# A change to a kernel

A Trainium2 kernel in raw Bass. Each change is traced through the code before it is run; then its result is given, and at the end why.

## The inputs

From the reference program:

~~~python
D_MODEL = 1024
BATCH = 1
SEQ = 512
DEPTH = 2
N_EVEN = (DEPTH + 1) // 2
N_ODD = DEPTH // 2
ALPHA = (2 * DEPTH) ** 0.25
BETA = (8 * DEPTH) ** -0.25
LN_EPS = 1e-5
MLSTM_HEADS = 4
RET_HEADS = 4
HEAD_DIM = D_MODEL // 8
MLSTM_W = MLSTM_HEADS * HEAD_DIM
RET_W = RET_HEADS * HEAD_DIM
CHUNK = 128
CONV_WIDTH = 4
IN0_SPLITS = (MLSTM_W, 2 * MLSTM_W, 3 * MLSTM_W, 4 * MLSTM_W,
              4 * MLSTM_W + MLSTM_HEADS, 4 * MLSTM_W + 2 * MLSTM_HEADS,
              4 * MLSTM_W + 2 * MLSTM_HEADS + RET_W,
              4 * MLSTM_W + 2 * MLSTM_HEADS + 2 * RET_W,
              4 * MLSTM_W + 2 * MLSTM_HEADS + 3 * RET_W)
IN0_COLS = 4 * MLSTM_W + 2 * MLSTM_HEADS + 4 * RET_W
DIL_HEADS = 8
DIL_DH = D_MODEL // 16
DIL_W = DIL_HEADS * DIL_DH
DIL_CONFIGS = ((128, 1), (512, 4), (2048, 16))
IN1_COLS = len(DIL_CONFIGS) * 3 * DIL_W
N_EXPERTS = 32
N_GROUPS = 4
EXPERTS_PER_GROUP = N_EXPERTS // N_GROUPS
TOP_K = 2
D_EXPERT = D_MODEL // 4
MOE_BLOCK = 128
def setup_inputs(seed: int = 0) -> dict:
    key = jax.random.key(seed)
    ks = jax.random.split(key, 18)
    f32 = jnp.float32
    def nrm(k, shape, scale):
        return jax.random.normal(k, shape, f32) * scale
    return {
        "x": nrm(ks[0], (BATCH, SEQ, D_MODEL), 1.0),
        "w_in_even": nrm(ks[1], (N_EVEN, D_MODEL, IN0_COLS), D_MODEL ** -0.5),
        "i_bias": nrm(ks[2], (N_EVEN, MLSTM_HEADS), 0.1),
        "f_bias": jnp.linspace(3.0, 6.0, MLSTM_HEADS)[None] + nrm(ks[3], (N_EVEN, MLSTM_HEADS), 0.1),
        "conv_w": nrm(ks[4], (N_EVEN, CONV_WIDTH, 2 * MLSTM_W), CONV_WIDTH ** -0.5),
        "conv_b": nrm(ks[5], (N_EVEN, 2 * MLSTM_W), 0.02),
        "mlstm_norm_g": 1.0 + nrm(ks[6], (N_EVEN, MLSTM_W), 0.02),
        "ret_norm_g": 1.0 + nrm(ks[7], (N_EVEN, RET_W), 0.02),
        "w_out_even": nrm(ks[8], (N_EVEN, MLSTM_W + RET_W, D_MODEL), (MLSTM_W + RET_W) ** -0.5 * BETA),
        "w_in_odd": nrm(ks[9], (N_ODD, D_MODEL, IN1_COLS), D_MODEL ** -0.5),
        "w_out_odd": nrm(ks[10], (N_ODD, DIL_W, D_MODEL), DIL_W ** -0.5 * BETA),
        "router_w": nrm(ks[11], (D_MODEL, N_EXPERTS), D_MODEL ** -0.5),
        "router_bias": nrm(ks[12], (N_EXPERTS,), 0.01),
        "w_gate": nrm(ks[13], (DEPTH, N_EXPERTS, D_MODEL, D_EXPERT), D_MODEL ** -0.5),
        "w_up": nrm(ks[14], (DEPTH, N_EXPERTS, D_MODEL, D_EXPERT), D_MODEL ** -0.5),
        "w_down": nrm(ks[15], (DEPTH, N_EXPERTS, D_EXPERT, D_MODEL), D_EXPERT ** -0.5 * BETA),
        "ln_g": 1.0 + nrm(ks[16], (DEPTH, 2, D_MODEL), 0.02),
        "ln_b": nrm(ks[17], (DEPTH, 2, D_MODEL), 0.02),
    }
def setup_inputs(seed=0):
    import zlib
    import numpy as np
    out = dict(_drawn_inputs(seed))
    spreads = {}
    factors = {'i_bias': 200.0, 'conv_b': 3.12, 'ret_norm_g': 3.468}
    for name, (base, spread) in spreads.items():
        noise = np.random.default_rng([zlib.crc32(name.encode()), seed]).standard_normal(out[name].shape)
        drawn = base * np.exp(spread * noise) if base else spread * noise
        out[name] = __import__('jax').numpy.asarray(drawn.astype(out[name].dtype))
    for name, factor in factors.items():
        out[name] = (out[name] * factor).astype(out[name].dtype)
    return out
~~~

## The kernel

This version passes the check below. Parts that the changes do not touch are left out, as marked.

~~~python
import concourse.bass as bass
from concourse import mybir
from contextlib import ExitStack, contextmanager
class Count:
    def __init__(self, eng, name="count"):
        self.eng, self.reg = eng, eng.alloc_register(name)
    def wait(self, sem, value, met):
        self.eng.reg_mov(self.reg, value)
        value = self.eng.snap(self.reg)
        self.eng.wait_ge(met, 1)
        self.eng.wait_ge(sem, value)
class Order:
    def __init__(self, eng, sem, count=None):
        self.eng, self.sem, self.n, self.loop = eng, sem, 0, None
        self.count = count or Count(eng)
    def __call__(self, ins, plain=False):
        self.n += 1
        ins.then_inc(self.sem, 1)
        value = self.n if self.loop is None else self.loop + self.n
        if plain:
            self.count.wait(self.sem, value, self.sem)
        else:
            self.eng.wait_ge(self.sem, value)
    @contextmanager
    def rolled(self, i, per_iter, iters):
        start = self.n
        self.loop, self.n = i * per_iter + start, 0
        yield
        assert self.n == per_iter, f"{self.n} links per iteration, not {per_iter}"
        self.loop, self.n = None, start + per_iter * iters
def trunk(nc, x, w_in_even, i_bias, f_bias, conv_w, conv_b, mlstm_norm_g, ret_norm_g, w_out_even,
# ... lines 32 to 35 left out
    ds = bass.ds
    P = 128
    T, D = x.shape[1], x.shape[2]
    NT, KT = T // P, D // P
    HD = D // 8
    NH = 4
    VW = HD + 1
    DH = D // 16
    E, EG = w_gate.shape[1], 8
    F = w_gate.shape[3]
    B = 64
    NBLK = 48
    NPAIR = NBLK // 2
    NCOL = NPAIR + 4
    EMPTY = 4096
# ... lines 51 to 55 left out
    OFF = (0, 512, 896, 1152)
# ... lines 57 to 61 left out
    with ctx:
        KB = 1024
        BASE = 20 * KB
        class Zone:
            def __init__(self, start, size):
                self.at, self.end = start, start + size
            def take(self, name, shape, dt):
                n = 1
                for s in shape[1:]:
                    n *= s
                n *= 2 if dt == bf16 else 4
                t = nc.alloc_sbuf_tensor_at(name, shape, dt, offset=self.at)
                self.at += (n + 31) // 32 * 32
                assert self.at <= self.end, name
                return t
# ... lines 77 to 81 left out
        before = const.take("before", [P, P], bf16)
        ones_bf = const.take("ones_bf", [P, P], bf16)
        rw = const.take("rw", [P, KT, E], f32)
# ... lines 85 to 88 left out
        lgam = const.take("lgam", [P, NH], f32)
# ... lines 90 to 92 left out
        sel4 = const.take("sel4", [4, NH, P], f32)
        cwr = Zone(const.at, 4 * KB).take("cwr", [5, D], f32)
# ... lines 95 to 97 left out
        rstd = const.take("rstd", [P, 8], f32)
        nmr = const.take("nmr", [P, 8], f32)
        nwt = const.take("nwt", [P, 8], f32)
        one = const.take("one", [P, 1], f32)
        h = Zone(BASE + 18 * KB, 16 * KB).take("h", [P, NT, D], f32)
        XZ = BASE + 34 * KB
        z = Zone(XZ, 32 * KB)
        xt_hi = z.take("xt_hi", [P, KT, T], f32r)
# ... lines 106 to 112 stand in the diff
        z = Zone(XZ, 32 * KB)
        qz = [z.take(f"qz{i}", [P, 3, T], f32) for i in range(2)]
        sc = [z.take(f"sc{i}", [P, NT, 256], f32) for i in range(2)]
        ptt = [z.take(f"ptt{i}", [P, NT, 256], f32) for i in range(2)]
        bh = [z.take(f"bh{i}", [P, 2, 256], f32) for i in range(2)]
        z = Zone(XZ, 32 * KB)
        ht = z.take("ht", [P, KT, T], f32)
        z = Zone(XZ, 32 * KB)
        h_lo = z.take("h_lo", [P, NT, D], f32r)
        h_hi = z.take("h_hi", [P, NT, D], f32r)
# ... lines 123 to 128 stand in the diff
        qk = z.take("qk", [P, 2, 2, NH, T], f32)
        v = z.take("v", [P, 2, NT, NH, VW], f32)
        pads = Zone(z.at, 8 * KB)
        wif_hi = pads.take("wif_hi", [P, KT, P], f32r)
        wif_lo = pads.take("wif_lo", [P, KT, P], f32r)
        og = z.take("og", [P, 2, NT, NH * HD], f32)
        mb = z.take("mb", [P, NH, T], f32)
# ... lines 136 to 139 left out
        gn = z.take("gn", [P, 2, NH * HD], f32)
# ... lines 141 to 143 left out
        z = Zone(R + 48 * KB, 90 * KB)
# ... lines 145 to 161 left out
        aoh = z.take("aoh", [P, 8, P], f32)
        bv = z.take("bv", [P, 8, 2 * NCOL], f32)
# ... lines 164 to 179 left out
        pick = z.take("pick", [P, NT, 2 * P], f32r)
        pick0 = z.take("pick0", [P, NT, P], f32)
# ... lines 182 to 196 left out
        ni = z.take("ni", [1, 3], i32)
# ... lines 198 to 201 left out
        eq = z.take("eq", [P, 8, NCOL], f32)
        td = z.take("td", [P, NCOL], i32)
        gt = z.take("gt", [P, NCOL], f32)
# ... lines 205 to 209 left out
        bank = [ctx.enter_context(nc.psum_tensor(f"bank{i}", [P, 512], f32)) for i in range(8)]
# ... lines 211 to 215 left out
        x_in, gate_in, cw_in, gb_in, gn_in, rw_in = (sem(s) for s in
# ... lines 217 to 221 left out
        w_hi, w_lo = sem("w_hi_ready"), sem("w_lo_ready")
# ... lines 223 to 233 left out
        ks_ready, s_ready, d_ready, pt_ready, o_ready = (sem(s) for s in
# ... lines 235 to 240 left out
        pick_ready, pick_o = ([sem(f"{s}{l}") for l in range(2)] for s in ("pick_ready", "pick_order"))
        rt_ps, rt_sb, lg_ps, aff_ready = (sem(s) for s in
            ("router_xt_in_psum", "router_xt_ready", "logits_in_psum", "affinities_ready"))
        oh_ready, cnt_ps, blk_ready, ab_ready, tb_ps, tb_ready = (sem(s) for s in
# ... lines 245 to 265 left out
        first_right, reloaded = sem("first_weights_right"), [sem(f"first_weights_reloaded{l}") for l in range(2)]
        xe, xo = w_in_even[0], w_in_odd[0]
        woe, woo = w_out_even[0], w_out_odd[0]
        U_WOUT, U_ODD, U_ODDV, U_WOUT2 = 16, 20, 32, 38
# ... lines 270 to 279 left out
        def _(sp):
            sp.dma_start(h[:, :, :], x[0].rearrange("(t p) d -> p t d", p=P)).then_inc(x_in, 16)
            def load_unit(u, slot, w, row0, col):
                sp.wait_ge(w_lo, u + 1)
                sp.dma_start(raw[slot][:, :, :], unit_src(w, row0, col)).then_inc(raw_in[slot], 16)
            def load_ln(n):
                for t in (2, 3) if n else ():
                    wait_ln(sp, n - 1, t)
# ... lines 288 to 290 left out
            def load_gate_up(l, par, experts, done):
                for b, e in enumerate(experts):
                    for i, w in enumerate((w_gate, w_up)):
                        sp.dma_start(wgu[:, par, b, i, :, :].rearrange("p k f -> p (k f)"),
                                     w[l][ds(e, 1)].rearrange("a (p k) f -> p (a k f)", p=P)).then_inc(done, 16)
            def load_down(l, par, experts, done):
                for b, e in enumerate(experts):
                    sp.dma_start(wd[:, par, b, :, :].rearrange("p k n -> p (k n)"),
                                 w_down[l][ds(e, 1)].rearrange("a (p k) n -> p (a k n)", p=P)).then_inc(done, 16)
# ... lines 300 to 305 left out
            def expert_weights(l):
                sp.wait_ge(blk_ready, l + 1)
                iters = sp.value_load(ni[0:1, 1:2], min_val=1, max_val=NBLK // 4)
# ... lines 309 to 311 left out
                with sp.If(wrong > 0):
                    for par in range(2):
                        sp.wait_ge(wgu_in[l][par], 64)
                        sp.wait_ge(wd_in[l][par], 32)
# ... lines 316 to 319 left out
                    sp.wait_ge(reloaded[l], 12 * 16)
                sp.sem_inc(first_right, 1)
                with sp.Fori(1, iters) as it:
                    e = [block_experts(4 * it + 2 * par) for par in range(2)]
                    for par in range(2):
                        sp.wait_ge(gu_done[l], 2 * it + par + 1)
                        load_gate_up(l, par, e[par], wgu_in[l][par])
                    for par in range(2):
                        sp.wait_ge(dn_done[l], 2 * it + par + 1)
                        load_down(l, par, e[par], wd_in[l][par])
            def load_y(l):
                sp.wait_ge(moe_done[l], 1)
                for t in range(NT):
                    sp.dma_start(y2[t][:, :], y_rows[l][2 * t * P:2 * (t + 1) * P, :]
                                 .rearrange("(p c) d -> p (c d)", c=2)).then_inc(y2_in[t], 16)
            with sp.Fori(0, 2) as j:
                for i in range(4):
                    for half in range(2):
# ... lines 338 to 346 stand in the diff
            load_ln(1)
            expert_weights(0)
            load_y(0)
            with sp.Fori(0, 3) as g:
                for i in range(2):
                    for half in range(2):
                        load_unit(4 * g + (U_ODD + 2 * i + half), half, xo, half * 4 * P,
                                  ds(g * (3 * C) + i * C, C))
# ... lines 355 to 362 left out
            for hp in range(4):
                sp.wait_ge(oe_ready, 4 * hp + 4 + 2)
                sp.dma_start(farv[:, :, 2 * DH * hp:2 * DH * (hp + 1)],
                             q3[:, 1, hp, :].rearrange("p (a c) -> p a c", a=NT)).then_inc(far_out, 16)
            sp.dma_start(farv[:, :, 8 * DH:8 * DH + 8], ms[:, 1, :, :]).then_inc(far_out, 16)
            sp.dma_start(farv[:, :, 8 * DH + 8:], dn[:, 1, :, :]).then_inc(far_out, 16)
            sp.wait_ge(far_out, 6 * 16)
            fart = far.rearrange("(t p) c -> p t c", p=P)
            sp.dma_start(me[:, :, :], fart[:, :, 8 * DH:]).then_inc(far_in, 16)
            sp.dma_start(q3[:, 2, :, :], fart[:, :, 0:8 * DH]).then_inc(far_in, 16)
            sp.wait_ge(yo_ready, 4)
            early_down(1)
            sp.wait_ge(unit_done, U_WOUT2 + 2 + 2)
# ... lines 376 to 379 left out
            for t in range(NT):
                wait_ln(sp, 3, t)
                sp.dma_start(out[0, t * P:(t + 1) * P, :], h[:, t, :]).then_inc(out_stored, 16)
            sp.wait_ge(out_stored, 16 * NT)
        @block.gpsimd
        def _(pool):
# ... lines 386 to 453 left out
            pool.tensor_tensor(og[:, 1, :, :], og[:, 1, :, :],
                               gn[:, 1:2, :].to_broadcast([P, NT, NH * HD]), ALU.mult).then_inc(og_ready, 1)
            pool.wait_ge(og_ready, 1)
            def masked_m(pair):
                for par in range(2):
# ... lines 459 to 461 left out
                    pool.tensor_tensor(
                        mbd[par][:, :, :], mb[:, n - NH, :].rearrange("p (j t) -> p j t", t=P),
                        mask[:, None, :].to_broadcast([P, NT, P]), ALU.add).then_inc(mbd_ready, 1)
            def head_gain(pair):
                for par in range(2):
# ... lines 467 to 469 left out
                    dst = og[:, branch, :, hd * HD:(hd + 1) * HD]
                    other = dst if branch else gn[:, 0:1, hd * HD:(hd + 1) * HD].to_broadcast([P, NT, HD])
                    pool.tensor_tensor(dst, hm[par][:, :, :], other, ALU.mult).then_inc(y_done, 1)
# ... lines 473 to 479 left out
            def ln_shift(n):
                pool.wait_ge(ln_in, 32 * (n + 1))
                for t in (0, 2):
                    pool.wait_ge(ln_scaled, 2 * n + t // 2 + 1)
                    pool.tensor_tensor(h[:, t, :], h[:, t, :], lngb[:, 1, :], ALU.add).then_inc(ln_out[0], 1)
            def dispatch(l):
# ... lines 486 to 494 left out
                pool.wait_ge(lg_ps, l + 1)
# ... lines 496 to 498 left out
                pool.wait_ge(tb_ready, l + 1)
# ... lines 500 to 502 left out
                iters = pool.value_load(ni[0:1, 1:2], min_val=1, max_val=NBLK // 4)
                with pool.Fori(0, iters) as it, moved.rolled(it, 2, 0):
                    for par in range(2):
# ... lines 506 to 508 left out
                        link.count.wait(y_out[l][par], 16 * it + 16, consts)
                        moved(pool.tensor_copy(sidx[par][:, :], td[:, ds(col, 1)]), plain=True)
                        scatter(par, yt[par][:, :])
                for par in range(2):
                    link.count.wait(y_out[l][par], 16 * iters + 16, consts)
# ... lines 514 to 522 left out
            def stage_q(hp, par):
# ... lines 524 to 528 left out
                else:
                    link.count.wait(qz_ready, 2 * hp + (par + 1), consts)
# ... lines 531 to 536 left out
            with pool.Fori(1, 4) as hp:
                for par in range(2):
                    pool.wait_ge(sb_ready, 4 * hp + (2 * par - 2))
                    pool.wait_ge(bh_ready, 2 * hp + par)
                    link.count.wait(s2_ready, 4 * hp + 2 * par, consts)
# ... lines 542 to 551 left out
        def _(act):
# ... lines 553 to 562 left out
            act.dma_start(gn[:, 0, :], mlstm_norm_g.to_broadcast([P, NH * HD])).then_inc(gn_in, 16)
            act.dma_start(gn[:, 1, :], ret_norm_g.to_broadcast([P, NH * HD])).then_inc(gn_in, 16)
            act.dma_start(rw[:, :, :], router_w.rearrange("(k p) e -> p k e", p=P)).then_inc(rw_in, 16)
            act.dma_start(rb[:, :], router_bias.rearrange("(a e) -> a e", a=1).to_broadcast([P, E]))\
               .then_inc(rw_in, 16)
# ... lines 568 to 649 left out
            act.activation(en[:, :, :], uc[:, :, 32:32 + NH], ACT.Exp).then_inc(en_sb, 1)
# ... lines 651 to 656 left out
            split_unit(U_WOUT + 3, 1)
            def ln_normalise(n):
                act.wait_ge(ln_nmr, n + 1)
                for t in range(NT):
                    act.activation(h[:, t, :], h[:, t, :], ACT.Identity, scale=rstd[:, t:t + 1],
                                   bias=nmr[:, t:t + 1]).then_inc(ln_norm, 1)
            def router(l):
                for t in range(NT):
                    act.wait_ge(rt_ps, NT * l + t + 1)
                    for b in range(2):
                        ins = act.activation(ht[:, 4 * b:4 * b + 4, t * P:(t + 1) * P],
                                             bank[2 * (t % 2) + b][:, :].rearrange("p (k t) -> p k t", t=P),
                                             ACT.Copy)
                    ins.then_inc(rt_sb, 1)
                for t in range(NT):
                    act.activation(h_hi[:, t, :], h[:, t, :], ACT.Copy).then_inc(hi_ready, 1)
                act.wait_ge(lg_ps, l + 1)
# ... lines 674 to 681 stand in the diff
                                   ACT.Copy).then_inc(xgt_a[l], 1)
                def silu(q, par):
                    act.wait_ge(gu_done[l], q + (par + 3))
                    act.wait_ge(hh_ready[l], q + (par + 1))
                    act.activation(sg[par][:, :], bank[2 + par][:, 0:F], ACT.Silu).then_inc(sg_ready[l], 1)
                def hidden_t(q, par):
                    act.wait_ge(ht_tr[l], q + (par + 3))
                    act.wait_ge(dn_done[l], q + (par + 1))
                    act.activation(htt[par][:, :, :], bank[4][:, 0:2 * P].rearrange("p (k t) -> p k t", t=P),
                                   ACT.Copy).then_inc(ht_sb[l], 1)
                def y_gated(q, par, it):
                    act.wait_ge(dn_done[l], q + (par + 3))
                    act.wait_ge(y_out[l][par], 16 * it + 16)
                    act.activation(yt[par][:, 0:512], bank[5][:, :], ACT.Copy,
# ... lines 696 to 701 stand in the diff
                    silu(q, 1)
                    for par in range(2):
                        keep_rows(it + 1, par)
                        hidden_t(q, par)
                        y_gated(q, par, it)
            ln_normalise(0)
            router(0)
            experts(0)
            ln_normalise(1)
            split_xt(16, KT)
            for u in range(2):
                split_unit(U_ODD + u, u)
            def odd_evac(c, st, dst, src_of, scale=1.0):
                evacuate(c, [(dst(b), src_of(bank[st + b][:, :])) for b in range(2)], scale)
# ... lines 716 to 766 left out
        def _(dve):
            link = Order(dve, dve_o)
            dve.sem_inc(w_lo, 2)
# ... lines 770 to 779 left out
            def split_unit(u, slot):
                dve.wait_ge(w_hi, u + 1)
                dve.tensor_tensor(wl[slot][:, :, :], raw[slot][:, :, :], wh[slot][:, :, :], ALU.subtract)\
                   .then_inc(w_lo, 1)
# ... lines 784 to 831 left out
            with dve.Fori(0, 2) as j:
                for i in range(4):
# ... lines 834 to 838 left out
                    elif i == 2:
                        dsts = [(v[:, ds(j, 1), b, :, 0:HD].rearrange("p a h e -> p (a h) e"),
                                 bank[st + b][:, :].rearrange("p (h e) -> p h e", e=HD)) for b in (2, 3)]
                    else:
                        dsts = [(og[:, ds(j, 1), b, :].rearrange("p a t -> p (a t)"), bank[st + b][:, :])
# ... lines 844 to 852 left out
            def weigh(pair):
                for par in range(2):
# ... lines 855 to 868 stand in the diff
                for c in range(8):
                    ins = dve.bn_stats(stat[:, c, :], src_of(c // NT, c % NT))
# ... lines 871 to 875 left out
            def pair_normalise(pair, src_of):
                for par in range(2):
                    if pair:
                        dve.wait_ge(y_done, 2 * pair + par - 1)
                    for t in range(NT):
                        c = NT * par + t
                        ins = dve.tensor_scalar(hm[par][:, t, :], src_of(par, t), mv[:, c, 0:1], rstd[:, c:c + 1],
# ... lines 883 to 885 left out
            def finish_retention(pair):
                def out_of(par, t):
                    return bank[6 + par][:, t * HD:(t + 1) * HD]
                dve.wait_ge(o_ready, 2 * pair + 2)
                pair_stats(out_of)
                pair_normalise(pair, out_of)
                dve.tensor_copy(nwt[:, 0:1], rstd[:, 0:1]).then_inc(o_read, 1)
            def finish_mlstm(pair):
                hd = 2 * pair - NH
                dve.wait_ge(o_ready, 2 * pair + 2)
# ... lines 896 to 902 left out
                link(dve.scalar_tensor_tensor(nwt[:, :], nmr[:, :], -1.0, nmr[:, :], ALU.mult, ALU.max))
                link(dve.tensor_tensor(nwt[:, :].rearrange("p (h t) -> p h t", t=NT),
                                       nwt[:, :].rearrange("p (h t) -> p h t", t=NT),
                                       en[:, :, hd:hd + 2].rearrange("p t h -> p h t"), ALU.max))
                link(dve.reciprocal(nwt[:, :], nwt[:, :]))
                for par in range(2):
                    for t in range(NT):
                        c = NT * par + t
                        ins = dve.scalar_tensor_tensor(hm[par][:, t, :], mlstm_out(par, t)[:, 0:HD], nwt[:, c:c + 1],
                                                       og[:, 0, t, (hd + par) * HD:(hd + par + 1) * HD],
                                                       ALU.mult, ALU.mult)
                ins.then_inc(o_read, 1)
                dve.wait_ge(o_read, pair + 1)
# ... lines 916 to 921 stand in the diff
            weigh(2)
            finish_retention(1)
# ... lines 924 to 928 left out
            def residual(chunk, units, st, half):
                dve.wait_ge(unit_done, units + 2)
                for t in range(NT):
                    hs = h[:, t, half * C:(half + 1) * C]
                    ins = dve.scalar_tensor_tensor(hs, hs, ALPHA, bank[st + t][:, :], ALU.mult, ALU.add)
# ... lines 934 to 938 left out
            def layer_norm(n):
# ... lines 940 to 943 left out
                dve.scalar_tensor_tensor(nmr[:, 0:NT], mv[:, 0:NT, 0], -1.0, rstd[:, 0:NT], ALU.mult, ALU.mult)\
                   .then_inc(ln_nmr, 1)
                dve.wait_ge(ln_in, 32 * (n + 1))
                for t in range(NT):
                    dve.wait_ge(ln_norm, 4 * n + t + 1)
                    ins = dve.tensor_tensor(h[:, t, :], h[:, t, :], lngb[:, 0, :], ALU.mult)
                    if t % 2 == 0:
                        ins.then_inc(ln_scaled, 1)
# ... lines 952 to 958 stand in the diff
                dve.wait_ge(rw_in, 32)
                link(dve.tensor_tensor(sel[:, :, :], aff[:, :, :], rb[:, None, :].to_broadcast([P, NT, E]), ALU.add))
                for t in range(NT):
                    for g in range(E // EG):
                        ins = dve.max(m8g[:, t, g, :], sel[:, t, EG * g:EG * (g + 1)])
                link(ins)
                link(dve.tensor_tensor(gs[:, :, 0:4], m8g[:, :, :, 0], m8g[:, :, :, 1], ALU.add))
# ... lines 966 to 972 left out
                link(dve.tensor_tensor(pen[:, :, :], row(4)[:, None, :].to_broadcast([P, NT, 4]),
                                       gif[:, :, None].to_broadcast([P, NT, 4]), ALU.is_equal))
# ... lines 975 to 989 left out
                dve.tensor_tensor(ohs[:, :, :], oh[:, 0, :, :], oh[:, 1, :, :], ALU.add).then_inc(oh_ready, 1)
# ... lines 991 to 998 left out
                link(dve.tensor_tensor(cm[:, :, :], bank[5][:, P:P + E, None].to_broadcast([P, E, 8]),
                                       thr[:, None, :].to_broadcast([P, E, 8]), ALU.is_gt))
                link(dve.tensor_reduce(nb[:, :], cm[:, :, :], AX.X, ALU.add))
                link(dve.tensor_tensor_scan(bend[:, :], one[:, 0:1].to_broadcast([P, E]), nb[:, :], 0.0,
                                            ALU.mult, ALU.add))
                link(dve.tensor_tensor(bst[:, :], bend[:, :], nb[:, :], ALU.subtract))
                link(dve.tensor_scalar(bst[:, :], bst[:, :], float(B), None, ALU.mult))
                link(dve.tensor_tensor(pos[:, :, :], bank[5][:, 0:NT * E].rearrange("p (t e) -> p t e", e=E),
                                       bst[:, None, :].to_broadcast([P, NT, E]), ALU.add))
# ... lines 1008 to 1010 left out
                link(dve.tensor_reduce(dest[:, :], t1[:, :, :, :].rearrange("p c t e -> p (c t) e"), AX.X, ALU.add))
# ... lines 1012 to 1014 left out
                link(dve.scalar_tensor_tensor(rm[:, :], pf[:, :], -float(P), dest[:, :], ALU.mult, ALU.add))
                link(dve.tensor_tensor(aoh[:, :, :], row(P)[:, None, :].to_broadcast([P, 8, P]),
# ... lines 1017 to 1022 stand in the diff
                        val[:, :, :].rearrange("p c t -> p (c t)")[:, :, None].to_broadcast([P, 8, NCOL]), ALU.mult)
                ins.then_inc(ab_ready, 1)
                link(dve.tensor_tensor(cmp[0:1, :, :], bend[0:1, None, :].to_broadcast([1, NBLK, E]),
                                       row(NBLK)[0:1, :, None].to_broadcast([1, NBLK, E]), ALU.is_le))
                link(dve.tensor_reduce(ber[0:1, :], cmp[0:1, :, :], AX.X, ALU.add))
                link(dve.tensor_scalar(be[0:1, :], ber[0:1, :], float(E - 1), None, ALU.min))
                link(dve.tensor_scalar(ni[0:1, 0:1], bend[0:1, E - 1:E], 3.0, None, ALU.add))
# ... lines 1030 to 1054 stand in the diff
                                    bank[1][:, :].rearrange("p (k t) -> p k t", k=2)).then_inc(xgt_d[l], 1)
                def hidden(q, par):
                    dve.wait_ge(sg_ready[l], q + (par + 1))
                    dve.wait_ge(ht_tr[l], q + (par + 1))
                    dve.tensor_tensor(hh[par][:, :], sg[par][:, :], bank[2 + par][:, F:2 * F], ALU.mult)\
                       .then_inc(hh_ready[l], 1)
                def y_gated(q, par, it):
                    dve.wait_ge(dn_done[l], q + (par + 3))
                    dve.wait_ge(y_out[l][par], 16 * it + 16)
                    dve.tensor_scalar(yt[par][:, 512:D], bank[6][:, :], gt[:, ds(q + par, 1)], None, ALU.mult)\
# ... lines 1065 to 1071 stand in the diff
                    hidden(q, 1)
# ... lines 1073 to 1079 stand in the diff
                    dve.wait_ge(y2_in[t], 16 * (l + 1))
                    link(dve.scalar_tensor_tensor(h[:, t, :], h[:, t, :], ALPHA, y2[t][:, 0:D], ALU.mult, ALU.add))
                    link(dve.tensor_tensor(h[:, t, :], h[:, t, :], y2[t][:, D:2 * D], ALU.add))
# ... lines 1083 to 1085 left out
            split_xt(8, KT)
            split_unit(U_WOUT + 2, 0)
            split_unit(U_WOUT + 3, 1)
# ... lines 1089 to 1096 stand in the diff
            for u in range(2):
                split_unit(U_ODD + u, u)
            def odd_evac(c, st, dst, src_of, scale=None):
                evacuate(c, [(dst(b), src_of(bank[st + b][:, :])) for b in (2, 3)], scale)
# ... lines 1101 to 1106 left out
            with dve.Fori(1, 3) as g:
                for i, t in enumerate((q3, k3)):
                    split_unit(4 * g + (U_ODD + 2 * i + 2), 0)
                    odd_evac(2 * g + (10 + i), 4 * i,
                             lambda b: t[:, ds(g, 1), b, :].rearrange("p g (a j) -> p (g a) j", a=4),
# ... lines 1112 to 1118 left out
            def biased(hp, k):
# ... lines 1120 to 1124 left out
                else:
                    link.count.wait(s2_ready, 4 * hp + (k + 3), consts)
# ... lines 1127 to 1169 left out
            link(dve.tensor_tensor(dsum[:, :, :], dsum[:, :, :], mx[:, :, :], ALU.add))
# ... lines 1171 to 1175 left out
            for hp in range(4):
                ins = dve.tensor_tensor(near_out(hp), near_out(hp),
                                        w1[:, :, 2 * hp:2 * hp + 2, None].to_broadcast([P, NT, 2, DH]), ALU.mult)
            link(ins)
            for hp in range(4):
                dve.wait_ge(far_scaled, hp + 1)
                o2 = q3[:, 2, :, 2 * DH * hp:2 * DH * (hp + 1)].rearrange("p t (u c) -> p t u c", u=2)
                dve.tensor_tensor(near_out(hp), near_out(hp), o2, ALU.add).then_inc(yo_ready, 1)
            split_xt(24, 4)
# ... lines 1185 to 1192 stand in the diff
        def _(pe):
            pe.sem_inc(unit_done, 2)
            pe.sem_inc(s2_ready, 2)
# ... lines 1196 to 1200 left out
            def transpose_tiles(nk, src):
                for k in range(nk):
                    for t in range(NT):
                        ins = pe.transpose(bank[k][:, t * P:(t + 1) * P], src(k, t), ident[:, :])
                    ins.then_inc(xt_ps, 1)
            def unit(u, slot, half, out_of, x_cols=None, nk=8):
                pe.wait_ge(w_lo, u + 3)
# ... lines 1208 to 1232 left out
            pe.wait_ge(xt_l, KT)
# ... lines 1234 to 1261 left out
            def scores(pair):
                for par in range(2):
# ... lines 1264 to 1268 left out
                    dst = (bank[b][:, :], bank[b + 1][:, 0:384], bank[b + 2][:, 0:256], bank[b + 1][:, 384:512])
                    for kb in range(NT):
                        ins = pe.matmul(dst[kb], ks[par][:, kb * P:(kb + 1) * P],
                                        qk[:, 1 - n // NH, 0, n % NH, kb * P:T], start=True, stop=True)
                    ins.then_inc(s_ready, 1)
            def mix(pair):
                for par in range(2):
# ... lines 1276 to 1279 left out
                    for t in range(NT):
                        if n < NH:
                            dst, width = bank[6 + par][:, t * HD:(t + 1) * HD], HD
                        else:
# ... lines 1284 to 1290 stand in the diff
            for pair in range(4):
                if pair < 3:
# ... lines 1293 to 1296 left out
            transpose_tiles(KT, lambda k, t: og[:, k // 4, t, (k % 4) * HD:(k % 4 + 1) * HD])
            pe.wait_ge(xt_l, 2 * KT)
# ... lines 1299 to 1304 stand in the diff
                        pe.wait_ge(rt_sb, NT * l + t - 1)
                    for k in range(KT):
# ... lines 1307 to 1319 stand in the diff
                        ins = pe.matmul(bank[5][:, t * E:(t + 1) * E], (before if s == t else ones_bf)[:, :],
                                        ohs[:, s, :], start=(s == 0), stop=(s == t))
                for s in range(NT):
# ... lines 1323 to 1338 stand in the diff
                        pe.wait_ge(xgt_a[l], 2 * n + half)
                        pe.wait_ge(xgt_d[l], 2 * n + half)
                    for k in range(4):
                        for t in range(NT):
                            for i, part in enumerate((h_hi, h_lo)):
                                ins = pe.matmul(bank[k // 2][:, (k % 2) * 2 * P:(k % 2 + 1) * 2 * P],
                                                part[:, t, 4 * half + k:D:KT], pick[:, t, :],
                                                start=(t == 0 and i == 0), stop=(t == NT - 1 and i == 1))
                    ins.then_inc(xg_tr[l], 1)
                def gate_up(q, par, it):
# ... lines 1349 to 1352 left out
                    for k in range(KT):
                        for b in range(2):
                            ins = pe.matmul(bank[2 + par][B * b:B * (b + 1), :], xgt[:, k, P * par + B * b:P * par + B * (b + 1)],
                                            wgu[:, par, b, :, k, :], start=(k == 0), stop=(k == KT - 1))
                    ins.then_inc(gu_done[l], 1)
                def down(q, par, it):
# ... lines 1359 to 1370 left out
                                                wd[:, par, b, k, n * 512:(n + 1) * 512],
                                                start=(k == 0), stop=(k == 1))
# ... lines 1373 to 1378 stand in the diff
                    gate_up(q, 1, it)
                    for par in range(2):
# ... lines 1381 to 1383 left out
            experts(0)
# ... lines 1385 to 1387 left out
            transpose_tiles(KT, lambda k, t: h[:, t, k * P:(k + 1) * P])
            pe.wait_ge(xt_l, 3 * KT)
# ... lines 1390 to 1460 left out
            pe.wait_ge(xt_l, 3 * KT + 4)
# ... lines 1462 to 1467 left out
def kernel(**inputs):
# ... lines 1469 to 1474 left out
    for name in _INS:
        a = _np.ascontiguousarray(inputs[name])
        arrays[f"in_{name}"] = a
        args.append(nc.dram_tensor(f"in_{name}", a.shape, _mybir.dt.from_np(a.dtype), kind="ExternalInput").ap())
# ... lines 1479 to 1482 left out
~~~

## The check

Each version is built for the chip and then run in the instruction-level simulator with its race detector on. The run must end, and the outputs must be finite and agree with the reference within bounds. A version can fail by a data race, a semaphore race, a deadlock, NaN or inf, wrong values, a read of memory that it has not written, or a refusal by the build. The simulator fills memory that was never written with NaN and refuses most reads of bytes that still belong to an earlier tile. The race detector takes semaphore waits and drains, with what follows from them, as order. Queue order serves between TensorE's matmuls and transposes, except in the row-tile case below; on another engine it does not order a compute instruction's write after an earlier compute instruction's read, whatever the distance. It also counts as data races, when nothing orders them, two engines on one PSUM bank and 32-partition quadrant, reads included; two matmuls from different row tiles of one tiling mode into one bank and quadrant; and two Pool instructions in which different Q7 cores both read or both write the same 16 partitions, the cores being counted from each operand's start partition. A wait on an engine's compute instruction covers its earlier compute instructions. Most reads of SBUF or PSUM bytes last written under another tensor's name are refused, padding included.

## Change 1, to the kernel above

~~~diff
--- before.py
+++ after.py
@@ -106,7 +106,7 @@
         xt_lo = z.take("xt_lo", [P, KT, T], f32r)
         z = Zone(XZ, 32 * KB)
         ks = [z.take(f"ks{i}", [P, T], f32) for i in range(2)]
-        pt = [z.take(f"pt{i}", [P, 1280], f32) for i in range(2)]
+        pt = [[z.take(f"pt0{i}", [P, 1280], f32) for i in range(2)]]
         dd = [z.take(f"dd{i}", [P, 1280], f32) for i in range(2)]
         mbd = [z.take(f"mbd{i}", [P, NT, P], f32) for i in range(2)]
         hm = [z.take(f"hm{i}", [P, NT, HD], f32) for i in range(2)]
@@ -123,6 +123,8 @@
         R = BASE + 66 * KB
         z = Zone(R, 48 * KB)
         raw = [z.take(f"raw{i}", [P, 4, C], f32) for i in range(2)]
+        z2 = Zone(R, 16 * KB)
+        pt.append([z2.take(f"pt1{i}", [P, 1280], f32) for i in range(2)])
         wh = [z.take(f"wh{i}", [P, 4, C], f32r) for i in range(2)]
         wl = [z.take(f"wl{i}", [P, 4, C], f32r) for i in range(2)]
         z = Zone(R + 48 * KB, 90 * KB)
@@ -338,9 +340,10 @@
                         load_unit(8 * j + 2 * i + half, half, xe, half * 4 * P, ds(j * IN_QR + i * C, C))
             load_ln(0)
             for c in range(2):
+                if c:
+                    sp.wait_ge(o_ready, 8)
                 for half in range(2):
                     load_unit(U_WOUT + 2 * c + half, half, woe, half * 4 * P, slice(c * C, (c + 1) * C))
-            sp.wait_ge(o_ready, 8)
             early_down(0)
             sp.wait_ge(unit_done, U_ODD + 2)
             early_gate_up(0)
@@ -674,8 +677,6 @@
                 act.activation(aff[:, :, :], bank[4][:, 0:NT * E].rearrange("p (t e) -> p t e", e=E),
                                ACT.Sigmoid).then_inc(aff_ready, 1)
             def experts(l):
-                act.wait_ge(tb_ready, l + 1)
-                iters = act.value_load(ni[0:1, 1:2], min_val=1, max_val=NBLK // 4)
                 def keep_rows(n, half):
                     act.wait_ge(xg_tr[l], 2 * n + (half + 1))
                     act.activation(xgt[:, 4 * half:4 * half + 2, :], bank[0][:, :].rearrange("p (k t) -> p k t", k=2),
@@ -696,6 +697,8 @@
                                    scale=gt[:, ds(q + par, 1)]).then_inc(ya_ready[l], 1)
                 for half in range(2):
                     keep_rows(0, half)
+                act.wait_ge(tb_ready, l + 1)
+                iters = act.value_load(ni[0:1, 1:2], min_val=1, max_val=NBLK // 4)
                 with act.Fori(0, iters) as it:
                     q = 2 * it
                     silu(q, 0)
@@ -855,14 +858,16 @@
                     n = 2 * pair + par
                     dve.wait_ge(s_ready, n + 1)
                     dve.wait_ge(d_ready, n + 1)
-                    if pair:
+                    if pair == 2:
+                        dve.wait_ge(o_ready, n - 3)
+                    if pair == 3:
                         dve.wait_ge(o_ready, n - 1)
                     b = 3 * par
                     src = (bank[b][:, :], bank[b + 1][:, 0:384], bank[b + 2][:, 0:256], bank[b + 1][:, 384:512])
                     for kb in range(NT):
                         w = T - P * kb
                         o = 0 if n < NH else OFF[kb]
-                        ins = dve.tensor_tensor(pt[par][:, OFF[kb]:OFF[kb] + w], src[kb], dd[par][:, o:o + w],
+                        ins = dve.tensor_tensor(pt[pair % 2][par][:, OFF[kb]:OFF[kb] + w], src[kb], dd[par][:, o:o + w],
                                                 ALU.mult)
                     ins.then_inc(pt_ready, 1)
             def pair_stats(src_of):
@@ -916,6 +921,7 @@
                 pair_stats(lambda par, t: hm[par][:, t, :])
                 pair_normalise(pair, lambda par, t: hm[par][:, t, :])
             dve.wait_ge(og_ready, 1)
+            dve.wait_ge(w_lo, U_WOUT + 2 + 2)
             weigh(0)
             weigh(1)
             finish_retention(0)
@@ -952,7 +958,17 @@
                     else:
                         link(ins)
                         dve.tensor_tensor(h[:, t, :], h[:, t, :], lngb[:, 1, :], ALU.add).then_inc(ln_out[1], 1)
-            def route(l):
+            def picks(l, made, q):
+                for par in range(2):
+                    pair = ds(q + par, 1)
+                    made(dve.tensor_tensor(pick0[:, :, :], aoh[:, 0:NT, :],
+                                           eq[:, 0:NT, pair].to_broadcast([P, NT, P]), ALU.mult))
+                    for t in range(NT):
+                        ins = dve.scalar_tensor_tensor(pick[:, t, P * par:P * (par + 1)], aoh[:, NT + t, :],
+                                                       eq[:, NT + t, pair], pick0[:, t, :], ALU.mult, ALU.add)
+                    made(ins)
+                dve.tensor_copy(nwt[:, 0:1], rstd[:, 0:1]).then_inc(pick_ready[l], 1)
+            def route(l, made):
                 row = lambda n: row128[:, 0:n]
                 link(dve.memset(gs[:, :, :], -BIG))
                 dve.wait_ge(aff_ready, l + 1)
@@ -1017,6 +1033,7 @@
                                        rm[:, :, None].to_broadcast([P, 8, P]), ALU.is_equal))
                 link(dve.tensor_tensor(eq[:, :, :], row(NCOL)[:, None, :].to_broadcast([P, 8, NCOL]),
                                        pf[:, :, None].to_broadcast([P, 8, NCOL]), ALU.is_equal))
+                picks(l, made, 0)
                 for n, val in enumerate((dst_of, ga)):
                     ins = dve.tensor_tensor(
                         bv[:, :, n * NCOL:(n + 1) * NCOL], eq[:, :, :],
@@ -1030,25 +1047,7 @@
                 link(dve.tensor_tensor(cmp[0:1, 0, 0:4], ber[0:1, 0:4], row(4)[0:1, :], ALU.not_equal))
                 link(dve.tensor_reduce(ni[0:1, 2:3], cmp[0:1, 0, 0:4], AX.X, ALU.max))
                 dve.tensor_scalar(ni[0:1, 1:2], ni[0:1, 0:1], 2, None, ALU.arith_shift_right).then_inc(blk_ready, 1)
-                dve.wait_ge(tb_ps, l + 1)
-                tb = bank[6]
-                dve.tensor_scalar(td[:, :], tb[:, 0:NCOL], float(EMPTY), None, ALU.add)
-                dve.tensor_copy(gt[:, :], tb[:, NCOL:2 * NCOL]).then_inc(tb_ready, 1)
-            def experts(l):
-                dve.wait_ge(tb_ready, l + 1)
-                made = Order(dve, pick_o[l], link.count)
-                def picks(q):
-                    for par in range(2):
-                        pair = ds(q + par, 1)
-                        made(dve.tensor_tensor(pick0[:, :, :], aoh[:, 0:NT, :],
-                                               eq[:, 0:NT, pair].to_broadcast([P, NT, P]), ALU.mult))
-                        for t in range(NT):
-                            ins = dve.scalar_tensor_tensor(pick[:, t, P * par:P * (par + 1)], aoh[:, NT + t, :],
-                                                           eq[:, NT + t, pair], pick0[:, t, :], ALU.mult, ALU.add)
-                        made(ins)
-                    dve.tensor_copy(nwt[:, 0:1], rstd[:, 0:1]).then_inc(pick_ready[l], 1)
-                picks(0)
-                iters = dve.value_load(ni[0:1, 1:2], min_val=1, max_val=NBLK // 4)
+            def experts(l, made):
                 def keep_rows(n, half):
                     dve.wait_ge(xg_tr[l], 2 * n + (half + 1))
                     dve.tensor_copy(xgt[:, 4 * half + 2:4 * half + 4, :],
@@ -1065,7 +1064,12 @@
                        .then_inc(yd_ready[l], 1)
                 for half in range(2):
                     keep_rows(0, half)
-                picks(2)
+                picks(l, made, 2)
+                dve.wait_ge(tb_ps, l + 1)
+                tb = bank[6]
+                dve.tensor_scalar(td[:, :], tb[:, 0:NCOL], float(EMPTY), None, ALU.add)
+                dve.tensor_copy(gt[:, :], tb[:, NCOL:2 * NCOL]).then_inc(tb_ready, 1)
+                iters = dve.value_load(ni[0:1, 1:2], min_val=1, max_val=NBLK // 4)
                 with dve.Fori(0, iters) as it, made.rolled(it, 4, 0):
                     q = 2 * it
                     hidden(q, 0)
@@ -1073,7 +1077,7 @@
                     keep_rows(it + 1, 0)
                     y_gated(q, 0, it)
                     keep_rows(it + 1, 1)
-                    picks(q + 4)
+                    picks(l, made, q + 4)
                     y_gated(q, 1, it)
             def add_experts(l):
                 for t in range(NT):
@@ -1089,8 +1093,9 @@
             residual(8, U_WOUT + 2, 0, 0)
             residual(9, U_WOUT + 4, 4, 1)
             layer_norm(0)
-            route(0)
-            experts(0)
+            made = Order(dve, pick_o[0], link.count)
+            route(0, made)
+            experts(0, made)
             add_experts(0)
             layer_norm(1)
             split_xt(16, KT)
@@ -1185,8 +1190,9 @@
             residual(19, U_WOUT2 + 1, 4, 0)
             residual(20, U_WOUT2 + 2, 0, 1)
             layer_norm(2)
-            route(1)
-            experts(1)
+            made = Order(dve, pick_o[1], link.count)
+            route(1, made)
+            experts(1, made)
             add_experts(1)
             layer_norm(3)
         @block.tensor
@@ -1284,7 +1290,7 @@
                             dst, width = mlstm_out(par, t), VW
                         for kb in range(t + 1):
                             c = OFF[kb] + (t - kb) * P
-                            ins = pe.matmul(dst, pt[par][:, c:c + P], v[:, 1 - n // NH, kb, n % NH, 0:width],
+                            ins = pe.matmul(dst, pt[pair % 2][par][:, c:c + P], v[:, 1 - n // NH, kb, n % NH, 0:width],
                                             start=(kb == 0), stop=(kb == t))
                     ins.then_inc(o_ready, 1)
             scores(0)
@@ -1299,6 +1305,13 @@
             chunk(8, None, U_WOUT, 0, in_order)
             chunk(9, None, U_WOUT + 2, 4, in_order)
             def router(l):
+                pe.wait_ge(rw_in, 32)
+                def logits(t):
+                    pe.wait_ge(rt_sb, NT * l + t + 1)
+                    for k in range(KT):
+                        ins = pe.matmul(bank[4][:, t * E:(t + 1) * E], ht[:, k, t * P:(t + 1) * P], rw[:, k, :],
+                                        start=(k == 0), stop=(k == KT - 1))
+                    return ins
                 for t in range(NT):
                     wait_ln(pe, 2 * l, t)
                     if t >= 2:
@@ -1307,13 +1320,9 @@
                         ins = pe.transpose(bank[2 * (t % 2) + k // 4][:, (k % 4) * P:(k % 4 + 1) * P],
                                            h[:, t, k * P:(k + 1) * P], ident[:, :])
                     ins.then_inc(rt_ps, 1)
-                for t in range(NT):
-                    pe.wait_ge(rt_sb, NT * l + t + 1)
-                    pe.wait_ge(rw_in, 32)
-                    for k in range(KT):
-                        ins = pe.matmul(bank[4][:, t * E:(t + 1) * E], ht[:, k, t * P:(t + 1) * P], rw[:, k, :],
-                                        start=(k == 0), stop=(k == KT - 1))
-                ins.then_inc(lg_ps, 1)
+                    if t:
+                        logits(t - 1)
+                logits(NT - 1).then_inc(lg_ps, 1)
                 pe.wait_ge(oh_ready, l + 1)
                 for t in range(NT):
                     for s in range(t + 1):
@@ -1323,16 +1332,8 @@
                     ins = pe.matmul(bank[5][:, P:P + E], ones_bf[:, :], ohs[:, s, :],
                                     start=(s == 0), stop=(s == NT - 1))
                 ins.then_inc(cnt_ps, 1)
-                pe.wait_ge(ab_ready, l + 1)
-                for c in range(8):
-                    ins = pe.matmul(bank[6][:, 0:2 * NCOL], aoh[:, c, :], bv[:, c, :],
-                                    start=(c == 0), stop=(c == 7))
-                ins.then_inc(tb_ps, 1)
             def experts(l):
-                pe.wait_ge(tb_ready, l + 1)
-                pe.wait_ge(first_right, l + 1)
                 pe.wait_ge(lo_ready, NT * (l + 1))
-                iters = pe.value_load(ni[0:1, 1:2], min_val=1, max_val=NBLK // 4)
                 def rows(n, half):
                     pe.wait_ge(pick_ready[l], n + 1)
                     if not (isinstance(n, int) and half == 0):
@@ -1373,6 +1374,14 @@
                     ins.then_inc(dn_done[l], 1)
                 for half in range(2):
                     rows(0, half)
+                pe.wait_ge(ab_ready, l + 1)
+                for c in range(8):
+                    ins = pe.matmul(bank[6][:, 0:2 * NCOL], aoh[:, c, :], bv[:, c, :],
+                                    start=(c == 0), stop=(c == 7))
+                ins.then_inc(tb_ps, 1)
+                pe.wait_ge(tb_ready, l + 1)
+                iters = pe.value_load(ni[0:1, 1:2], min_val=1, max_val=NBLK // 4)
+                pe.wait_ge(first_right, l + 1)
                 with pe.Fori(0, iters) as it:
                     q = 2 * it
                     gate_up(q, 0, it)
~~~

### Trace

1. Hunks in order.
   - `pt` becomes `pt[pair % 2][par]`. `pt1{i}` is placed at `Zone(R, 16 * KB)`, over `raw`.
   - SP: the `o_ready` 8 wait moves before the load of units 18 and 19.
   - ACT experts: the `tb_ready` wait and `ni` load move after `keep_rows(0, ...)`.
   - DVE `weigh`: `o_ready` waits become none for pair 1, n-3 for pair 2, n-1 for pair 3. A `w_lo` 20 wait precedes `weigh(0)`.
   - DVE: `picks` leaves `experts`; picks 0 runs in `route` before `bv`. `td`/`gt` and the `ni` load follow picks 2.
   - PE: `mix` indexes the new `pt`. Router logits (bank 4) interleave with transposes (banks 0-3). Table matmul (bank 6), `tb_ready`, `ni` and `first_right` move after `rows(0, ...)`.

2. Bytes of `pt1`. Each buffer is 1280*4 = 5120 bytes, so both span R to R+10240. With C = 512, each `raw` is 8192 bytes, so all of `raw[0]` and 2 KiB of `raw[1]` lie beneath. Can `weigh(1)` overwrite a unit not yet split? `w_lo` starts at 2 and each DVE subtract adds 1, so unit 17 brings 20, exactly `dve.wait_ge(w_lo, U_WOUT + 2 + 2)`. Each subtract follows `wait_ge(w_hi, u + 1)`, so the ACT reads are covered too.

3. Could that wait hang, if units 16 and 17 were split later on DVE? The body of the even loop is partly left out. The printed later splits are `split_unit(U_WOUT + 2, 0)` and `+ 3` after `split_xt(8, KT)`. The odd loop splits two units ahead (`U_ODD + 2 * i + 2`). With the initial credit of 2, the same scheme ends the even loop at unit 17. Lines 924-928 are unseen, but nothing printed points to the splits being there.

4. Does the next load damage `pt1`? Units 18 and 19 now wait `o_ready` 8. `mix` posts one per par, 2*4 = 8, so the last, mix(3) par 1, is the final reader of `pt[1]`. The DVE writes precede it through `pt_ready`. The DMAs then rewrite all of `raw`, so no `raw` read meets bytes named `pt1`.

5. Does the SP wait close a cycle? ACT's split of unit 18 overwrites `wh[0]`, which PE needs for unit 16 in chunk 8, after all mixes. ACT work feeding the mixes therefore already had to precede that split. The printed `split_unit(U_WOUT + 3, 1)` follows the `en` exponent, and DVE's splits follow `finish_mlstm`. No cycle appears.

6. `weigh` by hand.
   - Pair 1 (n=2,3) writes `pt[1]`, with no earlier PE reader.
   - Pair 2 (n=4,5) rewrites `pt[0]` after `o_ready` 1 and 2, the ends of mix(0) par 0 and par 1.
   - Pair 3 (n=6,7) waits 5 and 6; pair 1's readers ended at 3 and 4.
   
   Do the dropped waits expose a bank? For n < 4, `mix` writes banks 6 and 7 while `weigh` reads 0-5. The mLSTM outputs are 4*129 = 516 columns and may spill into a score bank; `mlstm_out` is not printed. Pair 3 keeps its original wait, so weigh(3) is no more exposed to mix(2). weigh(2) can run beside mix(1), which is still in banks 6 and 7.

7. Router. At t=1 PE transposes into banks 2 and 3, then logits(0) waits `rt_sb` 4l+1, which needs only `rt_ps` 4l+1. At t=3, logits(2) waits 4l+3, and logits(3) waits 4l+4. ACT needs no logits to progress, so no cycle. Bank 4 was last read by `residual`; `wait_ln` on tile 0 follows DVE's scaling and hence that read. The groups in bank 4 run one after another, so each `start=True` clears bits only after its predecessor has finished; the Trainium skill's PSUM page says such a clear leaves data intact. `h_lo` overlays `ht`, and `lg_ps` still sits on the last logits matmul.

8. Early picks. `aoh` and `eq` are each linked before `picks(l, made, 0)`. `pick0` is waited through `made` before its use, `pick` before the `pick_ready` increment. For l=1, layer 0's PE reads of `pick` ended before DVE's last `keep_rows` waits on `xg_tr[0]`. Both `Order` objects still take `link.count`, and two picks give n = 8 before `rolled(it, 4, 0)`, as before.

9. PE `rows(0, 0)` lost its `tb_ready` wait. It needs banks 0 and 1 free: logits(3) waited for the last `rt_sb`. It needs `h_hi`/`h_lo` (`lo_ready` kept) and `pick` (`pick_ready` 1). `rows(0, 1)` waits `xgt_a` and `xgt_d` 1, posted by ACT and DVE with no table wait in front. PE then takes `ab_ready` (posted in `route`), posts `tb_ps`, and DVE posts `tb_ready`. The chain is acyclic; `first_right` comes from SP after `blk_ready`.

10. DVE `picks(l, made, 2)` rewrites `pick` after `keep_rows(0, 1)` waited `xg_tr` 2, when both row halves have been read. In the loop, `keep_rows(it + 1, 1)` precedes `picks(l, made, q + 4)` on every trip.

11. DVE's removed `tb_ready` wait also covered its own `ni` write. Is `value_load` now exposed? `ab_ready` is posted before the `ni` writes, so it does not cover them. But `made(...)` in picks 2 waits for DVE instructions issued after them, and such a wait covers earlier ones. That closes `ni`.

12. Is `gt` read by DVE too soon? On trip 0, `y_gated(q, 0, it)` waits `dn_done` 3. PE posts its loop increments after its own `tb_ready` wait, which carries the `gt` write. ACT waits `tb_ready` before its loop; Pool waits it before using `td`.

13. Bank 6: PE writes the table, DVE reads after `tb_ps`, and the next `down` follows PE's `tb_ready`. Bank 5 counts were read by DVE before `ab_ready`. ACT's early `xgt` copies follow `xg_tr`, which orders them after layer 0's `gate_up` reads. Whether `xgt` shares bytes with the routing scratch of `cmp` or `ber` is in left-out placement lines and stays unjudged.

14. Operands keep their dtypes, shapes and engines; the loops using `pair % 2` are plain Python. The riskiest access is `weigh(1)` writing `pt1` over `raw`, closed by `w_lo` 20 before it and `o_ready` 8 after it. Next is the DVE `ni` load, closed by the `made` waits. The unprinted placements leave some doubt; the printed lines lead to a forecast that the version passes.

Verdict before the run: it passes the check (chance of passing: 86 in 100).

### Result

The version passed the check.

## Why change 1 passed

A near version failed with a data race:

~~~text
PsumBankConflict: PSUM bank conflict (core 0): DVE READ(bank2) and the earlier PE WRITE(bank2) both use PSUM bank 2, partitions 0-31, and nothing orders them: the earlier instruction is PE instruction #922 and engine DVE is only synchronized with PE instructions through #908.
Prior Instruction I-4582 :  PE Matmult out=[dt.float32@bank2_set+256:[[512, 128], [1, 129]]] in=[dt.float32@v_106_set+1548:[[4128, 128], [1, 129]], dt.float32@pt00_78_set+1152:[[1280, 128], [1, 128]]] start_tensor_calc=False stop_tensor_calc=True tile_size=(128, 128) tile_position=(0, 0)  update:S[heads_out_ready]++1
[cut]
~~~

From that version to this one:

~~~diff
--- before.py
+++ after.py
@@ -859,6 +859,8 @@
                     dve.wait_ge(s_ready, n + 1)
                     dve.wait_ge(d_ready, n + 1)
-                    if pair >= 2:
+                    if pair == 2:
                         dve.wait_ge(o_ready, n - 3)
+                    if pair == 3:
+                        dve.wait_ge(o_ready, n - 1)
                     b = 3 * par
                     src = (bank[b][:, :], bank[b + 1][:, 0:384], bank[b + 2][:, 0:256], bank[b + 1][:, 384:512])
@@ -1046,10 +1048,5 @@
                 link(dve.tensor_reduce(ni[0:1, 2:3], cmp[0:1, 0, 0:4], AX.X, ALU.max))
                 dve.tensor_scalar(ni[0:1, 1:2], ni[0:1, 0:1], 2, None, ALU.arith_shift_right).then_inc(blk_ready, 1)
-                dve.wait_ge(tb_ps, l + 1)
-                tb = bank[6]
-                dve.tensor_scalar(td[:, :], tb[:, 0:NCOL], float(EMPTY), None, ALU.add)
-                dve.tensor_copy(gt[:, :], tb[:, NCOL:2 * NCOL]).then_inc(tb_ready, 1)
             def experts(l, made):
-                iters = dve.value_load(ni[0:1, 1:2], min_val=1, max_val=NBLK // 4)
                 def keep_rows(n, half):
                     dve.wait_ge(xg_tr[l], 2 * n + (half + 1))
@@ -1069,4 +1066,9 @@
                     keep_rows(0, half)
                 picks(l, made, 2)
+                dve.wait_ge(tb_ps, l + 1)
+                tb = bank[6]
+                dve.tensor_scalar(td[:, :], tb[:, 0:NCOL], float(EMPTY), None, ALU.add)
+                dve.tensor_copy(gt[:, :], tb[:, NCOL:2 * NCOL]).then_inc(tb_ready, 1)
+                iters = dve.value_load(ni[0:1, 1:2], min_val=1, max_val=NBLK // 4)
                 with dve.Fori(0, iters) as it, made.rolled(it, 4, 0):
                     q = 2 * it
~~~

The easiest place to break is `weigh(3)`. The mLSTM outputs of `mix(2)` share score banks. The near version's message prints a PE write at `bank2_set+256`, 129 columns wide, reading `pt00` at 1152. Since 1152 is `OFF[3]` in the `pair % 2 == 0` buffer, and the output is `VW` wide, this is pair 2, par 0 (n=4), t=3, kb=3.

The DVE reader is not named. It is likely `weigh(3)` par 0 reading `bank[b + 2][:, 0:256]` with b=0. The columns differ, but the check and the Trainium skill's PSUM page both count bank and 32-partition quadrant.

There `if pair >= 2` waited `o_ready` n-3 = 3 for n=6, the end of `mix(1)` par 0. The sync point #908 fits `s_ready` 7: four more score matmuls for par 1 and ten mix matmuls give #922.

In this version `if pair == 3: dve.wait_ge(o_ready, n - 1)` waits 5 and 6, the ends of both halves of `mix(2)`. Pair 2 can keep n-3, because `mix(1)` writes only banks 6 and 7, and 1 and 2 free `pt[0]`. The moved table read also differs between the versions, but the message does not involve it.

`pt1` over `raw` is held by `w_lo` 20 before and `o_ready` 8 after.

On a chip. No chip run of this version is shown, and a pass in the simulator leaves that open.

The trace in hindsight. The forecast was right. Step 6 decided it: it named the possible spill into a score bank and the waits 5 and 6 of pair 3. It closed the bank question by comparison with the original wait. The direct reason is that `o_ready` 5 and 6 end the two halves of `mix(2)`. Step 3 inferred from left-out lines that units 16 and 17 are split before `weigh(0)`; the pass shows that the `w_lo` 20 wait does not hang. Step 6's spill rested on the unprinted `mlstm_out`; the near message confirms outputs in bank 2. Step 13's doubt over `xgt` and the routing scratch is settled for the simulator only.

To carry over. When a buffer is doubled and its reuse wait is relaxed, check whether that wait also kept two engines off one PSUM bank, for each pair separately. Disjoint columns of a bank do not help.
